# A change to a kernel

A Trainium2 kernel in raw Bass. Each change is traced through the code before it is run; then its result is given, and at the end why.

## The inputs

From the reference program:

~~~python
D_MODEL = 1024
BATCH = 1
SEQ = 512
DEPTH = 2
ROPE_THETA = 10000.0
QBLOCK = 128
NORM_EPS = 1e-6
NEG_INF = -1e30
MLA_HEADS = 8
MLA_Q_LORA = 384
MLA_KV_LORA = 256
MLA_NOPE = 64
MLA_ROPE = 32
MLA_V = 64
SWA_HEADS = 8
SWA_KV_HEADS = 2
SWA_HD = 64
SWA_WINDOW = 128
DIFF_HEADS = 4
DIFF_HD = 64
FOX_HEADS = 8
FOX_HD = 64
FORGET_BIAS_MEAN = 3.0
EVEN_WIDTH = MLA_HEADS * MLA_V + SWA_HEADS * SWA_HD
ODD_WIDTH = DIFF_HEADS * 2 * DIFF_HD + FOX_HEADS * FOX_HD
EVEN_SPLITS = [MLA_Q_LORA, MLA_KV_LORA, MLA_ROPE, SWA_HEADS * SWA_HD,
               SWA_KV_HEADS * SWA_HD, SWA_KV_HEADS * SWA_HD, EVEN_WIDTH]
ODD_SPLITS = [DIFF_HEADS * 2 * DIFF_HD, DIFF_HEADS * 2 * DIFF_HD, DIFF_HEADS * 2 * DIFF_HD,
              FOX_HEADS * FOX_HD, FOX_HEADS * FOX_HD, FOX_HEADS * FOX_HD, FOX_HEADS, ODD_WIDTH]
EVEN_IN = sum(EVEN_SPLITS)
ODD_IN = sum(ODD_SPLITS)
DEPTH_2 = 1
HEAD_DIM = D_MODEL // 16
NSA_HEADS = 6
NSA_KV_GROUPS = 2
CMP_BLOCK = 32
CMP_STRIDE = 16
def setup_inputs(seed=0):
    out = dict(first_inputs(seed))
    for name, value in second_inputs(seed + 1).items():
        if name != "x":
            out[name + "_2"] = value
    return out
def setup_inputs(seed=0):
    import zlib
    import numpy as np
    out = dict(_drawn_inputs(seed))
    spreads = {}
    factors = {'b_ada': 2.783,
     'g_pre': 4.689,
     'g_post': 5.957,
     'ev_q_norm': 8.0,
     'ev_kv_norm': 8.0,
     'ev_sinks': 8.0,
     'od_subln': 8.0,
     'cmp_pos_2': 8.0,
     'w_ck1_2': 4.346,
     'w_ck2_2': 4.326,
     'hg_norm_w_2': 5.814,
     'rel_bias_2': 4.435}
    for name, (base, spread) in spreads.items():
        noise = np.random.default_rng([zlib.crc32(name.encode()), seed]).standard_normal(out[name].shape)
        drawn = base * np.exp(spread * noise) if base else spread * noise
        out[name] = jnp.asarray(drawn.astype(out[name].dtype))
    for name, factor in factors.items():
        out[name] = (out[name] * factor).astype(out[name].dtype)
    return out
~~~

## The kernel

This version passes the check below. Parts that the changes do not touch are left out, as marked.

~~~python
from contextlib import ExitStack
import math
import numpy as np
import concourse.bass as bass
from concourse import mybir
F32 = mybir.dt.float32
ALU = mybir.AluOpType
ACT = mybir.ActivationFunctionType
AX = mybir.AxisListType
P = 128
D = 1024
S = 512
# ... lines 13 to 16 left out
NH = 8
MN = 64
MQ = MN + RD
DH = 4
# ... lines 21 to 72 left out
def next_input(L, i):
    return [("hT", L, i, 0), ("hT", L, i, 1)]
# ... lines 75 to 82 left out
FILLERS = [
    [(("w", "gate0", 0), []), (("w", "gate0", 1), [])]
    + [(("ada", *STRIP_CHUNKS[0]), [("adas", *STRIP_CHUNKS[0])])]
    + [part for now, then, gate in zip(STRIP_CHUNKS, STRIP_CHUNKS[1:], GATES) for part in
       ((("w",) + gate[:-1], [gate]), (("ada", *then), [("adas", *then)]), (("w",) + gate[:-1], [strip_sum(now)]))]
    + [
       (("wo", 0, 0), []),
       (("wo", 0, 1), finish_tile(0, 0)[:3] + [strip_sum((1, 5))] + finish_tile(0, 0)[3:] + finish_tile(0, 1)
        + next_input(1, 0) + finish_tile(0, 2) + next_input(1, 1))],
    [(("w", "gate1", 0), [("gate1", 0, i) for i in range(2, T)]),
     (("w", "ff"), [("ff",)]),
     (("w", "fq"), [("fq", m) for m in range(4)]),
     (("w", "fk"), [("fk", m) for m in range(4)]),
     (("w", "fv"), [("fv", i) for i in range(T)]),
     (("w", "gate1", 1), [("gate1", 1, i) for i in range(T)]),
     (("wo", 1, 0), []),
     (("wo", 1, 1), finish_tile(1, 0) + finish_tile(1, 1) + next_input(2, 0) + finish_tile(1, 2))],
    [(("w", "nz"), [("nz", i) for i in range(1, T)]),
     (("w", "sbqk"), [("sbq", 0), ("sbq", 1), ("sbk", 0), ("sbk", 1)]),
     (("w", "sbvz"), [("sbvz", i) for i in range(T)]),
     (("w", "hf"), [("hf", m) for m in range(3)]),
     (("w", "hz"), [("hz", i) for i in range(T)]),
     (("w", "hq"), [("hq", m) for m in range(3)]),
     (("w", "hi"), [("hi", i) for i in range(T)]),
     (("wo", 2, 0), []),
     (("wo", 2, 1), heads_ahead(0) + heads_ahead(1) + heads_ahead(2)[:3])],
]
# ... lines 110 to 116 stand in the diff
    counts, done = [], []
    for n, steps in SPREAD[L]:
        mine, names = names[:n], names[n:]
        ends, total = [], 0
        for t in mine:
            total += UNITS.get(t[0], KT)
            ends.append((total, t))
        at = 0
        for k in range(1, steps + 1):
            upto = total * k // steps
            counts.append(upto - at)
            done.append([t for e, t in ends if at < e <= upto])
            at = upto
    assert not names
    return counts, done
def pr_plan():
    jobs, chunks = [], []
    def chunk(name, names):
        if name not in chunks:
            chunks.append(name)
        jobs.extend(names)
# ... lines 138 to 143 stand in the diff
            jobs.extend(next_input(L + 1, i))
    def fillers(L):
        for name, tiles in FILLERS[L]:
            chunk(name, tiles)
    jobs.append(("cols",))
    for c in range(4):
        if c == 3:
            jobs.extend(("hT", 0, k) for k in range(HT_FIRST))
        chunk(("ada", 0, c), [("adas", 0, c)])
        jobs.append(("adac", 0, c))
    jobs.extend(("hT", 0, k) for k in range(HT_FIRST, KT))
    chunk(("w", "cq"), [("cq", i) for i in range(T)])
    chunk(("w", "ckv"), [("ckv", i) for i in range(T)])
    jobs.append(("relrow", 0))
    jobs.append(("relrow", 1))
    chunk(("w", "sq"), [("sq", 0)] + [("cqT", i) for i in range(T)] + [("sq", 1)] + [("ckvT", i) for i in range(T)]
          + [("sqT", 0), ("sq", 2), ("sqT", 1), ("sq", 3), ("sqT", 2)])
    for w, t in (("uq", "mqT"), ("ukv", "mkT")):
        u = []
        for i in range(T + 1):
            if i < T:
                u += [(w, i, 0), (w, i, 1)]
            if (w, i) == ("uq", 0):
                u.append(("sqT", T - 1))
# ... lines 168 to 170 left out
    def with_transposes(a, b, ahead=()):
        u = []
        for i in range(T):
            if i == T - 1:
                u.extend(ahead)
            u.append((a, i))
            if i >= 1:
                u.append((b, i - 1))
        return u + [(b, T - 1)]
    chunk(("w", "skv"), with_transposes("skv", "skT")[:-1])
    jobs.append(("gate0", 0, 0))
    jobs.append(("skT", T - 1))
    fillers(0)
    last_tile(0)
    chunk(("w", "dq"), with_transposes("dq", "dqT", next_input(1, T - 1)))
    chunk(("w", "dk"), with_transposes("dk", "dkT"))
    chunk(("w", "dv"), [("dv", i) for i in range(T)])
    jobs.extend([("gate1", 0, 0), ("gate1", 0, 1)])
    fillers(1)
    last_tile(1)
    chunk(("w", "kvc"), [("vs", i) for i in range(T - 1)] + next_input(2, T - 1)
          + [("kc",), ("vc",), ("ks",), ("vs", T - 1)])
    chunk(("w", "kw"), [("kw",)] + [("vwg", i) for i in range(T)])
# ... lines 194 to 200 stand in the diff
            jobs.append(("kbT", c))
        if c == 0:
            jobs.extend([("ye", 2, 1), ("mE", T - 1, 0), ("mE", T - 1, 1), ("st", 0), ("ye", T - 1, 0)])
            continue
        if c < T - 1:
            jobs.append(("st", c))
        jobs.extend([("y", 2, c - 2, 1) if c > 1 else ("ye", T - 1, 1), ("mT", 2, c - 1, 0), ("y", 2, c - 1, 0)])
    jobs.extend([("y", 2, T - 2, 1), ("mT", 2, T - 1, 0), ("y", 2, T - 1, 0), ("y", 2, T - 1, 1)])
    chunk_end[("wo", 2, 0)] = chunk_end[("wo", 2, 1)] = len(jobs)
    return jobs, chunks, chunk_end
SIDE_BY_SIDE = ("swa", "cmp", "sel", "win")
def row_halves(n):
    return [h + n // 2 * r for h in range(n // 2) for r in range(2)]
def attention_plan(L):
    groups = []
    if L == 0:
        for i in range(T):
            groups.append(("mla", i, [[("mla", h, i)] for h in range(NH)]))
            groups.append(("swa", i, [[("swa", h, i)] for h in row_halves(NH)]))
    elif L == 1:
        groups += [("dif", i, [[("dif", 2 * h, i), ("dif", 2 * h + 1, i)] for h in range(DH)]) for i in range(T)]
        groups += [("fox", i, [[("fox", h, i)] for h in range(NH)]) for i in range(T)]
    else:
# ... lines 224 to 230 left out
    for c in chunks:
        if c[0] == "ada" and c[1:] in STRIP_CHUNKS:
            slots[c] = kept["ada"]
            continue
        if c[0] == "wo" and c[1] == 0:
            slots[c] = kept["gate", c[2]]
            continue
        slots[c] = turn % RING
        turn += 1
        if c[:2] == ("w", "gate0"):
            kept["gate", c[2]] = slots[c]
            kept["ada"] = turn % RING
    return slots
WCOLS = KT * 512
SIG_CLAMP = 44.0
NP = 4
HG_EARLY = (75, 82)
LOOK = 2
STICK_LOOK = 3
_CONSTS = ["cos_head", "sin_head", "cos_lat", "sin_lat", "causal", "strict", "window", "ident",
           "levels", "cmp_ok", "onehot_r"]
def two_block_kernel(nc, A, C, out):
    jobs, chunks, chunk_end = pr_plan()
# ... lines 254 to 259 stand in the diff
        b = turn[few] % (2 if few else 8)
        turn[few] += 1
        per_bank[b] += 1
        bank_of.append(b)
        nth.append(per_bank[b])
    with ExitStack() as ctx:
        def sb(name, shape):
            return ctx.enter_context(nc.sbuf_tensor(name, shape, F32))
        def bank(name):
            return ctx.enter_context(nc.psum_tensor(name, [P, 512], F32))
        def sem(name):
            return ctx.enter_context(nc.semaphore(name))
        PR = [bank(f"PR{i}") for i in range(2)]
        SCB = ctx.enter_context(nc.psum_tensor("SC", [P, 1024], F32))
        PTB = ctx.enter_context(nc.psum_tensor("PT", [P, 1024], F32))
        SC = [SCB[:, 0:512], SCB[:, 512:1024]]
        PT = [PTB[:, 0:512], PTB[:, 512:1024]]
        GB = [v[:, :].rearrange("p (r n) -> p r n", r=2) for v in (SCB, PTB)]
        OB = [bank(f"OB{i}") for i in range(2)]
        JB = PR + SC + PT + OB
        ring = sb("ring", [P, RING, WCOLS])
        x = sb("x", [P, T, D])
        hT = sb("hT", [P, KT, S])
        tok = sb("tok", [P, T, D])
# ... lines 284 to 311 left out
        sink = sb("sink", [P, 2, NH])
# ... lines 313 to 319 left out
        rsum = sb("rsum", [P, 16, NH])
        nmax = sb("nmax", [P, 16, NH])
        esink = sb("esink", [P, 16, NH])
        fbias = sb("fbias", [NH, 1])
# ... lines 324 to 339 left out
        a0 = carve([("mqT", (NH, S), MQ), ("mkT", (NH, S), MQ), ("mV", (T, NH * MN), P),
                    ("sqT", (4, S), P), ("skT", (S,), P), ("sV", (T, P), P), ("krr", (T, RD), P),
                    ("cqT", (3, S), P), ("ckvT", (2, S), P)])
        a1 = carve([("dqT", (DH, S), P), ("dkT", (DH, S), P), ("dV", (T, 512), P),
                    ("fqT", (NH, S), MN + 2), ("fkT", (NH, S), MN + 2), ("fV", (T, 512), P)])
        a2 = carve([("nqT", (3, S), P), ("ksT", (S,), P), ("kwT", (S,), P), ("vs", (T, P), P),
# ... lines 346 to 348 left out
                    ("gates", (T, 18), P), ("kcT", (NC,), P), ("vc", (NG, MN), NC),
# ... lines 350 to 393 left out
        frow = arena[0:NH, 16384:16896]
        nfrow = arena[0:NH, 16896:17408]
# ... lines 396 to 407 left out
        frow_in = sem("frow_in")
# ... lines 409 to 415 left out
        pool_seq = sem("pool_seq")
# ... lines 417 to 431 left out
        frow_s = sem("frow_s")
# ... lines 433 to 449 left out
        ob_free = sem("ob_free")
# ... lines 451 to 465 left out
        plan = [attention_plan(L) for L in range(3)]
        s_no, v_no, g_no, last_v = {}, {}, {}, {}
        s_units, v_units = [], []
        for L in range(3):
            for g, (kind, i, vus) in enumerate(plan[L]):
# ... lines 471 to 476 left out
                g_no[L, g] = len(g_no)
# ... lines 478 to 505 left out
        def score_operands(su):
# ... lines 507 to 517 left out
            if kind == "dif":
                r = 64 * (h % 2)
                return (a1["dqT"][r:r + 64, h // 2, q], a1["dkT"][r:r + 64, h // 2, 0:nk],
                        causal[:, tail], MN ** -0.5, nk)
            if kind == "fox":
                return a1["fqT"][:, h, q], a1["fkT"][:, h, 0:nk], causal[:, tail], 1.0, nk
            r, m = 64 * (h // HPG), h % HPG
            if kind == "cmp":
                return a2["nqT"][r:r + 64, m, q], a2["kcT"][r:r + 64, 0:blocks_seen(i)], a2["B"][:, h, S - nk + CB - 1::CS], 1.0, blocks_seen(i)
# ... lines 527 to 531 left out
        def value_blocks(su):
# ... lines 533 to 538 left out
            if kind == "dif":
                return [a1["dV"][:, k, (h // 2) * P:(h // 2) * P + P] for k in range(i + 1)]
            if kind == "fox":
                return [a1["fV"][:, k, h * 64:h * 64 + 64] for k in range(i + 1)]
# ... lines 543 to 558 left out
        def banks_back(eng, name):
            for b in range(2, 8):
                last = [q for q in range(prn[name] + 1) if bank_of[q] == b][-1]
                eng.wait_ge(pr_free[b], nth[last])
# ... lines 563 to 567 left out
        OFF1 = {n: o for n, o in zip(("dq", "dk", "dv", "fq", "fk", "fv", "ff", "gate"),
# ... lines 569 to 571 left out
        def chunk_parts(name):
# ... lines 573 to 589 left out
            at = {"cq": (ev, 0, 384), "ckv": (ev, 384, 288), "sq": (ev, 672, 512), "skv": (ev, 1184, 256),
                  "kvc": (w2, 384, 512), "kw": (w2, 896, 274), "nz": (w2, 1170, 384),
# ... lines 592 to 604 left out
        for name in (("gate0", 0, 0), ("gate1", 0, 0), ("gate1", 0, 1), ("nz", 0)):
# ... lines 606 to 613 left out
        def rows(ap, n, at=0):
            return bass.AP(ap.tensor, ap.offset + at, [[0, P], [1, n]])
        one = nc.dram_tensor("rel_row", [NSH, 640], F32, kind="Internal").ap()
        scr = nc.dram_tensor("rel_rows", [NSH, P, 640], F32, kind="Internal").ap()
        block = ctx.enter_context(nc.Block())
        @block.sync
        def _(sp):
            for n, c in enumerate(chunks):
                earlier = [o for o in chunks[:n] if slot[o] == slot[c]]
                if earlier:
                    sp.wait_ge(pr_done, chunk_end[earlier[-1]])
                if c == ("w", "gate0", 0):
                    used(sp, ("ukv", T - 1, 1))
                    sp.dma_start(bgate, rows(A["b_ada"], D, 2 * D)).then_inc(row_in, 16)
                    sp.dma_start(gpost, rows(A["g_post"], D)).then_inc(row_in, 16)
                    drained(sp, ("relrow", 1))
                    sp.dma_start(one, relrow).then_inc(rel_out, 16)
                if c == ("ada", 1, 4):
                    drained(sp, ("adag", 0, 1))
                    sp.dma_start(bgate, rows(A["b_ada"], D, ADA + 2 * D)).then_inc(row_in, 16)
                    sp.dma_start(gpost, rows(A["g_post"], D, D)).then_inc(row_in, 16)
                for where, src in chunk_parts(c)[2]:
                    if isinstance(where, tuple):
                        dst = w_view[c][:, :, where[0] * P + where[1] * MN:where[0] * P + where[1] * MN + MN]
# ... lines 638 to 643 stand in the diff
                if c == ("w", "kw"):
                    sp.wait_ge(rep_out, 16)
                    sp.wait_ge(ob_free, g_no[1, len(plan[1]) - 1] + 1)
                    sp.dma_start(a2["B"], bass.AP(scr.tensor, scr.offset + P - 1,
                                                  [[639, P], [640 * P, NSH], [1, S]])).then_inc(rel_in, 16)
            sp.wait_ge(ob_free, len(g_no))
            sp.dma_start(lng, rows(A["ln_g_2"], D)).then_inc(ln_in, 16)
            sp.dma_start(lnb, rows(A["ln_b_2"], D)).then_inc(ln_in, 16)
            for i in range(T - 1):
                sp.wait_ge(x_s, 2 * T + i + 1)
                sp.dma_start(out[0, i * P:i * P + P, :], x[:, i, :]).then_inc(y_out, 16)
            for h in range(2):
                w = slice(512 * h, 512 * h + 512)
                sp.wait_ge(out_s, h + 1)
                sp.dma_start(out[0, S - P:S, w], x[:, T - 1, w]).then_inc(y_out, 16)
            sp.wait_ge(y_out, 16 * (T + 1))
        @block.tensor
        def _(pe):
            count = [0]
            def begin(name):
                p = prn[name]
                assert p == count[0], (name, p, count[0])
                count[0] += 1
                if nth[p] > 1:
# ... lines 668 to 688 left out
            FEATURE = {"fq": P, "fk": P, "ff": NH, "sbq": P, "sbk": P, "hf": P, "hq": P}
            WIDTH = {"nz": 384, "hi": 384, "hz": 384}
# ... lines 691 to 701 left out
            def tile_matmuls(name):
                kind = name[0]
                if kind in ("mT", "hT"):
                    L, i, g = name[1:]
                    if kind == "mT" and g == 0:
                        pe.wait_ge(ob_free, g_no[L, 2 * i + 1 if L == 0 else T + i] + 1)
# ... lines 708 to 713 left out
                if kind == "mE":
                    i, g = name[1:]
                    if g == 0:
                        pe.wait_ge(ob_free, g_no[2, 3 * T + i] + 1)
# ... lines 718 to 776 left out
            def whole_tile(name):
                for _ in tile_matmuls(name):
                    pass
# ... lines 780 to 786 left out
            def attention(L):
                def values(v):
                    L_, g, j, sus = v_units[v]
                    su = sus[-1]
                    ob = OB[g_no[L, g] % 2]
                    if j == 0 and g_no[L, g] >= 2:
                        pe.wait_ge(ob_free, g_no[L, g] - 1)
# ... lines 794 to 808 left out
                for r, (v, (_, g, j, sus), new) in enumerate(steps(L)):
                    for s in new:
                        if s_units[s][2] == ("fox", 0, 0):
                            drained(pe, ("fv", T - 1))
                            pe.wait_ge(frow_in, 32 * NH)
# ... lines 814 to 828 left out
                        pe.wait_ge(pt_ev[v % 2], v // 2)
                    n = score_operands(su)[4]
                    nb = -(-n // P)
                    for b in range(nb):
                        w = min(P, n - b * P)
                        tr = pe.transpose(PT[v % 2][0:w, b * P:b * P + P], pb[:, s % NP, b * P:b * P + w],
                                          ident[:, :])
                    tr.then_inc(pt_done, 1)
                    filler(more - more // 2)
                    if not first:
                        values(v - 1)
                    first = False
                values(v)
            def mixed_late(i):
                b = begin(("mT", 2, i, 0))
                pe.wait_ge(hof, i + 1)
                for k in range(EARLY, KT):
                    tr = pe.transpose(b[:, (k - EARLY) * P:(k - EARLY + 1) * P], tok[:, i, k * P:k * P + P], ident[:, :])
                tr.then_inc(pr_done, 1)
            def result_late(i, h):
                freed(pe, ("mT", 2, i, 0))
                W = weights(("wo", 2, h))
                b = begin(("y", 2, i, h))
                for k in range(EARLY, KT):
# ... lines 853 to 862 stand in the diff
                    for name in next_input(L + 1, i):
                        whole_tile(name)
            pe.wait_ge(v_in, 16 * N_V)
            b = begin(("cols",))
            pe.transpose(b[:, 0:77], vrows[:, :], ident[0:77, 0:77]).then_inc(pr_done, 1)
            pe.wait_ge(pool_seq, 1)
            pe.wait_ge(cond_s, 1)
            for c in range(4):
                if c == 3:
                    make_hT(upto=HT_FIRST)
                W = weights(("ada", 0, c))
                b = begin(("adas", 0, c))
                w = P // STRIPS
                for k in range(KT):
                    j = k % STRIPS
                    mm = pe.matmul(b[w * j:w * j + w, :], cond[:, k:k + 1].to_broadcast([P, w]), W[:, k, :],
                                   start=(k < STRIPS), stop=(k >= KT - STRIPS))
                mm.then_inc(pr_done, 1)
                freed(pe, ("adas", 0, c))
                b = begin(("adac", 0, c))
                for m in range(4):
                    mm = pe.matmul(b[:, m:m + 1], (d1, d2)[c % 2][:, m * P:m * P + P], pick[:, :],
                                   start=True, stop=True)
                mm.then_inc(pr_done, 1)
# ... lines 887 to 894 left out
            pe.wait_ge(pool_seq, 2)
# ... lines 896 to 930 left out
            def roped(name, n, nt, tile):
                W = weights(("w", name[0]))
                for i in range(T + 1):
                    if name[0] == "dq" and i < T:
                        if i == T - 1:
                            for job in next_input(1, i):
                                whole_tile(job)
# ... lines 938 to 940 left out
                    if i == T and name[0] == "skv":
                        whole_tile(("gate0", 0, 0))
# ... lines 943 to 946 left out
            banks_back(pe, ("skT", T - 1))
# ... lines 948 to 954 left out
            whole_tile(("gate1", 0, 0))
            whole_tile(("gate1", 0, 1))
            banks_back(pe, ("gate1", 0, 1))
            attention(1)
            last_tile(1)
            W = weights(("w", "kvc"))
            for i in range(T - 1):
                input_ready(2, i)
                token_major(("vs", i), W, i, 384, P)
            for job in next_input(2, T - 1):
                whole_tile(job)
            input_ready(2, T - 1)
            for n, name in enumerate((("kc",), ("vc",), ("ks",))):
                feature_major(name, W, n * P)
            token_major(("vs", T - 1), W, T - 1, 384, P)
            pe.wait_ge(l2_in, 16 * N_L2)
            W = weights(("w", "kw"))
            feature_major(("kw",), W, 0)
            for i in range(T):
                token_major(("vwg", i), W, i, P, 146)
            W = weights(("w", "nq"))
            for m in range(3):
                feature_major(("nq", m), W, m * P)
            for n, name in (("k", "ckh"), ("v", "cvh")):
                W = weights(("w", f"c{n}1"))
# ... lines 980 to 985 stand in the diff
            for g in range(NG):
# ... lines 987 to 995 stand in the diff
                t = slice(c * P, c * P + P)
                pe.wait_ge(yr_s, c + 1)
                if c < T - 1:
                    transposes(("kbT", c), [kb[c][:, m, :] for m in range(3)])
                def level_products(m):
                    n = c * HP + m
                    G, y = GB[n % 2], Y[c]
                    if n >= 2:
                        pe.wait_ge(gc_s, n - 1)
                    halves = [slice(MN * r, MN * r + MN) for r in range(2)]
                    for l in range(GW // HB):
                        for b in range(P // HB):
                            u = slice(HB * b, HB * b + HB)
                            for r, q in enumerate(halves):
                                if l < GW // HB - 1:
                                    k_, q_ = y[l][q, m, u], y[l][q, m, u]
                                else:
                                    k_, q_ = a2["key"][q, c, m, u], a2["hq"][q, c, m, u]
                                pe.matmul(G[u, r, HB * l:HB * l + HB], k_, q_, start=True, stop=True)
                    for j in range(2):
                        for r, q in enumerate(halves):
                            u = slice(64 * j, 64 * j + HB)
                            pe.matmul(G[u, r, GW:GW + HB], y[5][q, m, u], y[5][q, m, 64 * j + HB:64 * j + 64],
# ... lines 1019 to 1052 left out
                if c == 0:
                    whole_tile(("ye", 2, 1))
                    pe.wait_ge(ob_free, len(g_no))
                else:
                    if c < T - 1:
                        chunk_state()
                    if c == 1:
                        whole_tile(("ye", T - 1, 1))
# ... lines 1061 to 1064 left out
                if c == 0:
                    for g in range(2):
                        whole_tile(("mE", T - 1, g))
# ... lines 1068 to 1071 left out
                if c == 0:
                    whole_tile(("ye", T - 1, 0))
# ... lines 1074 to 1081 left out
        def _(act):
# ... lines 1083 to 1123 left out
            def input_half(L, i):
                t = slice(i * P, i * P + P)
                if L == 1:
                    act.wait_ge(mod_s, 2)
                b = take(act, ("hT", L, i, 0))
                if L == 2:
                    ins = copy(hT[:, 0:4, t], heads(b[:, :]))
                else:
                    for k in range(4):
                        ins = act.activation(hT[:, k, t], b[:, k * P:k * P + P], ACT.Identity, scale=acol[:, k:k + 1],
                                             bias=modc[:, k:k + 1])
                        if k < 3:
                            link(ins)
                release(ins, ("hT", L, i, 0))
# ... lines 1138 to 1142 left out
                w = P if g else 4 * P
                release(copy(tok[:, i, 4 * P * g:4 * P * g + w], b[:, 0:w]), ("mE", i, g))
            def result_half(L, i):
                b = take(act, ("y", L, i, 0))
                release(copy(tok[:, i, 0:512], b[:, :]), ("y", L, i, 0))
            def residual_chain(L, i):
                c = slice(6 + i % 2, 7 + i % 2)
                for n in range(2 - L):
                    yield
                    hear(po_v, "po_v")
                    link(act.activation(rr[:, c], rv[:, c], ACT.Ln))
                    say(act.activation(rr[:, c], rr[:, c], ACT.Exp, scale=-0.5), po_e, "po_e")
                    for _ in range(3):
                        yield
            def tile_done(name):
                kind = name[0]
                if kind in ("gate0", "gate1"):
                    exp_neg(name, 512)
                elif kind in ("nz", "hz"):
                    exp_neg(name, 384)
                elif kind == "sbvz":
                    exp_neg(name, 256)
                elif kind == "ff":
# ... lines 1166 to 1176 stand in the diff
                    link(copy(a1["fqT"][0:MN, 2 * m, :], b[0:MN, :], MN ** -0.5))
                    release(copy(a1["fqT"][0:MN, 2 * m + 1, :], b[MN:P, :], MN ** -0.5), name)
                elif kind in ("sbq", "sbk"):
                    b = take(act, name)
                    release(copy(a2[kind][:, name[1], :], b[:, :], MN ** -0.5 if kind == "sbq" else 1.0), name)
                elif kind == "hq":
                    b = take(act, name)
                    release(copy(a2["hq"][:, :, name[1], :], heads(b[:, :])), name)
                elif kind == "hf":
                    chains.append(forget_tile(name[1]))
                elif kind == "mE":
                    mixed_ahead(*name[1:])
                elif kind == "mT" and name[3] == 0:
                    mixed_half(*name[1:3])
                elif kind == "hT" and name[3] == 0:
                    input_half(*name[1:3])
                elif kind == "y" and name[3] == 0:
                    result_half(*name[1:3])
                elif kind == "y":
                    chains.append(residual_chain(*name[1:3]))
            chains = []
            def forget_tile(m):
                key, u = a2["key"][:, :, m, :], a2["b"][:, m, :]
# ... lines 1200 to 1209 left out
            def attention(L):
# ... lines 1211 to 1229 left out
                for r_, (v, (_, g, j, sus), new) in enumerate(steps(L)):
# ... lines 1231 to 1238 left out
                    for s in new:
# ... lines 1240 to 1242 left out
                        row = g_no[L, sg] % 16
# ... lines 1244 to 1305 left out
                for j in range(2):
                    u = slice(64 * j, 64 * j + HB)
                    link(copy(w[u, :, 64 * j + HB:64 * j + 64], G[u, :, GW:GW + HB]))
                link(copy(w[0:64, :, 64:P], G[0:64, :, GW + HB:GW + HB + 64]))
                act.wait_ge(gs_s, n + 1)
                for b in range(P // HB):
                    u = slice(HB * b, HB * b + HB)
                    ins = copy(w[u, :, u], gs[n % 2][u, :, :])
                    if b < P // HB - 1:
                        link(ins)
                give(ins, gc_s, n + 1)
            def norm_square(i):
                n = slice(6 + i % 2, 7 + i % 2)
                hear(mean_s, "mean_s")
                say(act.activation(tok[:, i, :], ybuf2[:, i % 2, :], ACT.Square, bias=lam[:, n], accum_out=ss[:, 0:1]),
                    sq_s, "sq_s")
            def norm_factor(i):
                n = slice(6 + i % 2, 7 + i % 2)
                hear(po_v, "po_v")
                link(act.activation(rr[:, n], rv[:, n], ACT.Ln))
                say(act.activation(rr[:, n], rr[:, n], ACT.Exp, scale=-0.5), po_e, "po_e")
            def mixed_late(i):
                b = take(act, ("mT", 2, i, 0))
                release(copy(hT[:, EARLY:KT, i * P:i * P + P],
# ... lines 1330 to 1335 stand in the diff
                        pass
                result_half(L, i)
                for n in LEFT[L]:
                    input_half(L + 1, n)
                freed(act, ("y", L, i, 1))
                say(act.activation(stage[:, 0:D], tok[:, i, :], ACT.Square, accum_out=ss[:, 0:1]), sq_s, "sq_s")
                rsqrt()
                if L == 0:
                    rsqrt()
            nc.scalar.preload_act_table_set("natural_log_exp_and_others")
            act.dma_start(ident[:, :], C["ident"]).then_inc(v_in, 16)
            at = 0
            for src in (A["c"], A["b_ada"][0:1, 0:2 * D], A["b_ada"][1:2, 0:2 * D], A["g_pre"],
                        A["ev_q_norm"], A["ev_kv_norm"], A["cmp_pos_2"][0]):
                n = int(np.prod(src.shape)) // P
                act.dma_start(vrows[at:at + n, :], bass.AP(src.tensor, src.offset, [[P, n], [1, P]])).then_inc(v_in, 16)
                at += n
            act.dma_start(x[:, :, :], A["x"][0].rearrange("(i p) d -> p i d", p=P)).then_inc(x_in, 16)
            act.wait_ge(exp_b, 1)
            say(act.activation(cond[:, :], cond[:, :], ACT.Exp, scale=-1.0), exp_c, "exp_c")
            act.dma_start(onehot_r, C["onehot_r"]).then_inc(oh_in, 16)
            act.dma_start(tbl[0:32, :], A["rel_bias_2"]).then_inc(oh_in, 16)
            for dst, name in ((cosh_, "cos_head"), (sinh_, "sin_head"), (cosl, "cos_lat"), (sinl, "sin_lat")):
                act.dma_start(dst[:, :, :], C[name].rearrange("(i p) d -> p i d", p=P)).then_inc(c_in, 16)
            act.dma_start(causal[:, :], C["causal"]).then_inc(c_in, 16)
            act.dma_start(window[:, :], C["window"]).then_inc(c_in, 16)
            act.dma_start(sink[:, 0, :], rows(A["ev_sinks"], NH)).then_inc(c_in, 16)
# ... lines 1363 to 1404 left out
            for n in ("dq", "dk"):
                for i in range(T):
                    if n == "dq" and i == 2:
                        input_half(1, T - 1)
                    b = take(act, (n + "T", i))
                    release(copy(a1[n + "T"][:, :, i * P:i * P + P], heads(b[:, :])), (n + "T", i))
            for i in range(T):
                b = take(act, ("dv", i))
                release(copy(a1["dV"][:, i, :], b[:, :]), ("dv", i))
# ... lines 1414 to 1418 left out
            act.wait_ge(ob_free, g_no[1, len(plan[1]) - 1] + 1)
# ... lines 1420 to 1427 left out
            input_half(2, T - 1)
# ... lines 1429 to 1454 left out
            tile_done(("nz", 0))
# ... lines 1456 to 1486 left out
        def _(pool):
# ... lines 1488 to 1492 left out
            pool.memset(ones[:, :], 1.0).then_inc(pool_seq, 1)
            pool.wait_ge(pool_seq, 1)
            pool.memset(tbl[32:33, :], NEG).then_inc(pool_seq, 1)
            pool.wait_ge(pv_done, last_v[0, len(plan[0]) - 1] + 1)
            drained(pool, ("adag", 1, 1))
            pool.memset(a1["fqT"][MN:MN + 2, :, :], 1.0).then_inc(pool_seq, 1)
            pool.memset(a1["fkT"][MN:MN + 2, :, :], 1.0).then_inc(pool_seq, 1)
# ... lines 1500 to 1539 left out
            nsa = [g for g, e in enumerate(plan[2]) if e[0] != "sb"][-1]
# ... lines 1541 to 1555 left out
        def _(dve):
# ... lines 1557 to 1609 left out
            def input_half(L, i):
                t = slice(i * P, i * P + P)
                b = take(dve, ("hT", L, i, 1))
                if L == 2:
                    ins = dve.tensor_copy(hT[:, 4:8, t], b[:, :].rearrange("p (j t) -> p j t", j=4))
                else:
                    for k in range(4, KT):
                        ins = ts(hT[:, k, t], b[:, (k - 4) * P:(k - 3) * P], acol[:, k:k + 1], ALU.mult,
                                 modc[:, k:k + 1], ALU.add)
                        if k < KT - 1:
                            link(ins)
                release(ins, ("hT", L, i, 1))
# ... lines 1622 to 1697 left out
            def tile_done(name):
# ... lines 1699 to 1716 left out
                elif kind == "ff":
                    b = take(dve, name)
                    link(ts(d1[0:NH, :], b[0:NH, :], fbias[:, 0:1], ALU.add))
                    say(stt(d2[0:NH, :], d1[0:NH, :], -1.0, d1[0:NH, :], ALU.mult, ALU.min), ff_b, "ff_b")
                    hear(ff_a, "ff_a")
                    link(stt(d3[0:NH, :], d1[0:NH, :], 0.0, d2[0:NH, :], ALU.min, ALU.subtract))
                    release(dve.tensor_tensor_scan(frow, d3[0:NH, :], d3[0:NH, :], 0.0, ALU.add, ALU.bypass), name)
                    say(ts(nfrow, frow, -1.0, ALU.mult), frow_s, "frow_s")
                elif kind == "fk":
                    b = take(dve, name)
                    link(dve.tensor_copy(a1["fkT"][0:MN, 2 * i, :], b[0:MN, :]))
                    release(dve.tensor_copy(a1["fkT"][0:MN, 2 * i + 1, :], b[MN:P, :]), name)
                elif kind == "fv":
                    b = take(dve, name)
                    release(dve.tensor_copy(a1["fV"][:, i, :], b[:, :]), name)
                elif kind == "nz":
# ... lines 1733 to 1749 left out
                elif kind == "hT" and i == 1:
                    input_half(*name[1:3])
# ... lines 1752 to 1780 left out
            def finish_group(L, g, part=0):
                kind, i, vus = plan[L][g]
                no = g_no[L, g]
                dve.wait_ge(pv_done, last_v[L, g] + 1)
                ob, row = OB[no % 2], no % 16
                if kind in ("mla", "swa", "fox"):
                    den = rsum[:, row, :]
                    if kind == "swa":
                        link(tt(fr[:, 0:NH], den, esink[:, row, :], ALU.add))
                        den = fr[:, 0:NH]
                    link(dve.reciprocal(fr[:, 0:NH], den))
                    o = d1[:, :].rearrange("p (h d) -> p h d", h=NH)
                    link(tt(o, ob[:, :].rearrange("p (h d) -> p h d", h=NH), widen(fr[:, 0:NH], MN), ALU.mult))
                    dst = tok[:, i, 0:512] if kind == "mla" else tok[:, i, 512:1024]
                    give(tt(dst, dst, d1[:, :], ALU.mult), ob_free, no + 1)
                elif kind == "dif" and part == 0:
                    link(dve.reciprocal(fr[:, 0:DH], rsum[:, row, 0:NH:2]))
# ... lines 1798 to 1804 left out
                elif kind == "dif":
# ... lines 1806 to 1810 left out
                    give(tt(dst, dst, d1[:, :], ALU.mult), ob_free, no + 1)
                elif kind == "sb":
                    dst = tok[:, i, 384:640]
                    give(tt(dst, dst, ob[:, 0:256], ALU.mult), ob_free, no + 1)
                else:
# ... lines 1816 to 1820 left out
                    if br == 0:
                        give(tt(acc.rearrange("p (h d) -> p h d", h=NSH), o3, widen(fr[:, 0:NSH], MN), ALU.mult), ob_free, no + 1)
                    else:
                        o = d2[:, 0:384].rearrange("p (h d) -> p h d", h=NSH)
                        link(tt(o, o3, widen(fr[:, 0:NSH], MN), ALU.mult))
                        if br == 1:
                            give(tt(acc, acc, d2[:, 0:384], ALU.add), ob_free, no + 1)
                        else:
                            link(tt(acc, acc, d2[:, 0:384], ALU.add))
                            dst = tok[:, i, 0:384]
                            give(tt(dst, dst, acc, ALU.mult), ob_free, no + 1)
            def attention(L):
# ... lines 1833 to 1843 left out
                def finish_weights(v, g, sus):
                    s = s_no[sus[-1]]
                    n = score_operands(sus[-1])[4]
                    row = g_no[L, g] % 16
# ... lines 1848 to 1854 left out
                    if sus[-1][0] == "cmp":
                        dve.wait_ge(p_done, s + 1)
                        give(tt(pb[:, s % NP, 0:n], pb[:, s % NP, 0:n], a2["cmpok"][:, plan[L][g][1], 0:n], ALU.mult),
# ... lines 1858 to 1865 left out
                for r_, (v, (_, g, j, sus), new) in enumerate(steps(L)):
# ... lines 1867 to 1871 left out
                    for s in new:
                        _, sg, su, _ = s_units[s]
                        _, _, mask, scale, n = score_operands(su)
                        row, c = g_no[L, sg] % 16, su[1]
# ... lines 1876 to 1880 left out
                        elif s >= 2:
                            dve.wait_ge(p_done, s - 1)
                        z = masked_scores(s, n)
                        if su[0] == "sb":
                            give(tt(z, SC[s % 2][:, 0:n], mask, ALU.add), masked, s + 1)
                            stick_tail()
                            pending.append(s)
                            continue
                        start = sink[:, 1, c:c + 1] if su[0] == "swa" else 3.0e38
                        give(dve.tensor_tensor_reduce(out=z, in0=SC[s % 2][:, 0:n], in1=mask, scale=-scale,
                                                      scalar=start, op0=ALU.add, op1=ALU.min,
                                                      accum_out=nmax[:, row, c:c + 1]), masked, s + 1)
                    if new and new[-1] == len(s_units) - 1:
                        stick_tail()
                    if r_ == 0:
                        finish_weights(v, g, sus)
                    finish_gates()
                    if r_ and not stick_end:
                        close_behind(v - 1)
                    if r_ < len(schedule[L][1]):
                        for name in schedule[L][1][r_]:
                            tile_done(name)
                close_behind(v)
                finish_group(L, len(plan[L]) - 1)
# ... lines 1905 to 1910 stand in the diff
                        pass
                result_half(L, i)
                for n in LEFT[L]:
                    input_half(L + 1, n)
                hear(sq_s, "sq_s")
                rsqrt(ss[:, 0:1], 1, D, EPS)
                link(stt(yb, yb, rr[:, 0:1], grows[L][:, :], ALU.mult, ALU.mult))
                say(tt(x[:, i, :], x[:, i, :], yb, ALU.add), x_s, "x_s")
                if L == 0:
                    square_sum(i)
                    normalise_tile(i)
            b = take(dve, ("cols",))
            release(dve.tensor_copy(cols[:, :], b[:, 0:77]), ("cols",))
            say(ts(cond[:, :], cT[:, :], -CLAMP, ALU.max), exp_b, "exp_b")
            hear(exp_c, "exp_c")
            link(ts(cond[:, :], cond[:, :], 1.0, ALU.add))
            link(dve.reciprocal(cond[:, :], cond[:, :]))
            say(tt(cond[:, :], cT[:, :], cond[:, :], ALU.mult), cond_s, "cond_s")
            link(dve.tensor_reduce(pick[:, :], ident[:, ::P // STRIPS], AX.X, ALU.add))
            def first_sums(c):
                b = take(dve, ("adas", 0, c))
                release(dve.tensor_copy((d1, d2)[c % 2][:, :], b[:, :]), ("adas", 0, c))
            first_sums(0)
            dve.wait_ge(x_in, 16)
# ... lines 1935 to 1970 left out
            for i in range(T):
                if i >= 2:
                    used(dve, ("sqT", i - 2))
                b = take(dve, ("sq", i))[:, :].rearrange("p (n w) -> p n w", n=NH)
                u, w = rope(None, b, NH, MN, cosh_[:, i, :], sinh_[:, i, :])
# ... lines 1976 to 2007 left out
            for n in ("dq", "dk"):
                for i in range(T):
                    if i >= 2:
                        used(dve, (n + "T", i - 2))
                    if n == "dq" and i == 2:
                        input_half(1, T - 1)
                    b = take(dve, (n, i))[:, :].rearrange("p (n w) -> p n w", n=NH)
                    if n == "dk" and i < 2:
                        used(dve, ("dqT", i + 2))
                    u, w = rope(None, b, NH, MN, cosh_[:, i, :], sinh_[:, i, :])
                    release(tt(rtok[:, i % 2, :].rearrange("p (n w) -> p n w", n=NH), u, w, ALU.add), (n, i))
# ... lines 2019 to 2027 left out
            input_half(2, T - 1)
# ... lines 2029 to 2057 left out
            b = take(dve, ("kcT",))
            link(dve.tensor_copy(a2["kcT"][0:MN, :], b[0:MN, 0:NC]))
            release(dve.tensor_copy(a2["kcT"][MN:P, :], b[0:MN, NC:2 * NC]), ("kcT",))
            for g in range(NG):
                b = take(dve, ("vcT", g))
                release(dve.tensor_copy(a2["vc"][:, g, :], b[0:NC, 0:MN]), ("vcT", g))
            tile_done(("nz", 0))
# ... lines 2065 to 2208 left out
~~~

## The check

Each version is built for the chip and then run in the instruction-level simulator with its race detector on. The run must end, and the outputs must be finite and agree with the reference within bounds. A version can fail by a data race, a semaphore race, a deadlock, NaN or inf, wrong values, a read of memory that it has not written, or a refusal by the build. The simulator fills memory that was never written with NaN and refuses most reads of bytes that still belong to an earlier tile. The race detector takes semaphore waits and drains, with what follows from them, as order. Queue order serves between TensorE's matmuls and transposes, except in the row-tile case below; on another engine it does not order a compute instruction's write after an earlier compute instruction's read, whatever the distance. It also counts as data races, when nothing orders them, two engines on one PSUM bank and 32-partition quadrant, reads included; two matmuls from different row tiles of one tiling mode into one bank and quadrant; and two Pool instructions in which different Q7 cores both read or both write the same 16 partitions, the cores being counted from each operand's start partition. A wait on an engine's compute instruction covers its earlier compute instructions. Most reads of SBUF or PSUM bytes last written under another tensor's name are refused, padding included.

## Change 1, to the kernel above

~~~diff
--- before.py
+++ after.py
@@ -110,7 +110,7 @@
 HT_FIRST = 4
 STRIPS = 4
 SPREAD = [[(4, 5)] + [(3, 4)] * 6 + [(5, 9), (2, 1), (4, 10), (2, 1), (2, 9), (2, 5)], [(15, 15), (4, 12), (4, 8), (2, 1), (2, 5), (2, 1), (2, 1), (2, 5)], [(21, 65), (4, 13), (2, 1), (2, 3), (2, 1), (2, 3), (2, 1), (1, 1)]]
-LEFT = [(2,), (1, 2)]
+READY, LEFT = [(), (1,)], [(2,), (2,)]
 UNITS = {"adac": 1, "adas": 2, "adag": 1, "mT": 1, "hT": 1, "mE": 1, "ye": EARLY}
 def filler_schedule(L):
     names = [t for _, tiles in FILLERS[L] for t in tiles]
@@ -138,6 +138,8 @@
         chunk_end[name] = len(jobs)
     chunk_end = {}
     def last_tile(L):
+        for i in READY[L]:
+            jobs.extend(next_input(L + 1, i))
         jobs.extend(finish_tile(L, T - 1))
         chunk_end[("wo", L, 0)] = chunk_end[("wo", L, 1)] = len(jobs)
         for i in LEFT[L]:
@@ -194,7 +196,7 @@
     chunk(("w", "nq"), [("nq", m) for m in range(3)])
     chunk(("w", "ck1"), [("ckh",)])
     chunk(("w", "cv1"), [("cvh",)])
-    jobs.extend([("kcT",), ("vcT", 0), ("vcT", 1), ("nz", 0)])
+    jobs.extend([("nz", 0), ("kcT",), ("vcT", 0), ("vcT", 1)])
     fillers(2)
     for c in range(T):
         if c < T - 1:
@@ -254,6 +256,7 @@
     prn = {name: n for n, name in enumerate(jobs)}
     beside = {t for L in range(3) for _, tiles in FILLERS[L] for t in tiles}
     beside |= {("gate0", 0, 0), ("gate1", 0, 0), ("gate1", 0, 1), ("nz", 0)}
+    beside |= {t for L in range(2) for i in READY[L] for t in next_input(L + 1, i)}
     bank_of, nth, per_bank, turn = [], [], [0] * 8, [0, 0]
     for name in jobs:
         few = name in beside or name[0] in ("kbT", "st", "mE", "ye") or name[:2] in (("mT", 2), ("y", 2))
@@ -638,6 +641,12 @@
                     else:
                         dst = w_view[c][:, :, where]
                     sp.dma_start(dst, src).then_inc(w_in[slot[c]], 16)
+                if c == ("w", "fv"):
+                    sp.wait_ge(frow_s, 1)
+                    sp.wait_ge(pool_seq, 4)
+                    for h in range(NH):
+                        sp.dma_start(a1["fqT"][MN + 1:MN + 2, h, :], frow[h:h + 1, :]).then_inc(frow_in, 16)
+                        sp.dma_start(a1["fkT"][MN:MN + 1, h, :], nfrow[h:h + 1, :]).then_inc(frow_in, 16)
                 if c == ("w", "fk"):
                     sp.wait_ge(rel_out, 16)
                     sp.dma_start(scr, bass.AP(one.tensor, one.offset, [[640, NSH], [0, P], [1, 640]])).then_inc(rep_out, 16)
@@ -853,10 +862,13 @@
                     mm = pe.matmul(b[:, :], hT[:, k, i * P:i * P + P], W[:, k, :], start=(k == EARLY), stop=(k == KT - 1))
                 mm.then_inc(pr_done, 1)
             def last_tile(L):
-                pe.wait_ge(ob_free, g_no[L, len(plan[L]) - 1] + 1)
                 pe.wait_ge(masked, sum(e[0] <= L for e in s_units))
                 for r in range(2):
                     pe.wait_ge(pt_ev[r], (sum(e[0] <= L for e in v_units) + 1 - r) // 2)
+                for i in READY[L]:
+                    for name in next_input(L + 1, i):
+                        whole_tile(name)
+                pe.wait_ge(ob_free, g_no[L, len(plan[L]) - 1] + 1)
                 for name in finish_tile(L, T - 1):
                     whole_tile(name)
                 for i in LEFT[L]:
@@ -980,6 +992,7 @@
                 pe.wait_ge(blk_s, 1 if n == "k" else 2)
                 b = begin((name,))
                 contract(b[:, 0:NG * NC], lambda k: W[:, k, :], lambda k: blk[n][:, k, :], 16).then_inc(pr_done, 1)
+            whole_tile(("nz", 0))
             drained(pe, ("cvh",))
             b = begin(("kcT",))
             pe.matmul(b[0:MN, 0:NG * NC], a2["ck2"], a2["hk"], start=True, stop=True).then_inc(pr_done, 1)
@@ -987,9 +1000,8 @@
                 b = begin(("vcT", g))
                 pe.matmul(b[0:NC, 0:MN], a2["hv"][:, g * NC:g * NC + NC], a2["cv2"],
                           start=True, stop=True).then_inc(pr_done, 1)
-            whole_tile(("nz", 0))
             pe.wait_ge(rel_in, 16)
-            banks_back(pe, ("nz", 0))
+            banks_back(pe, ("vcT", 1))
             attention(2)
             pe.wait_ge(masked, len(s_units))
             for c in range(T):
@@ -1166,11 +1178,6 @@
                     act.wait_ge(ff_b, 1)
                     link(act.activation(d2[0:NH, :], d2[0:NH, :], ACT.Exp))
                     say(act.activation(d2[0:NH, :], d2[0:NH, :], ACT.Ln, bias=1.0), ff_a, "ff_a")
-                    act.wait_ge(frow_s, 1)
-                    act.wait_ge(pool_seq, 4)
-                    for h in range(NH):
-                        act.dma_start(a1["fqT"][MN + 1:MN + 2, h, :], frow[h:h + 1, :]).then_inc(frow_in, 16)
-                        act.dma_start(a1["fkT"][MN:MN + 1, h, :], nfrow[h:h + 1, :]).then_inc(frow_in, 16)
                 elif kind == "fq":
                     m = name[1]
                     b = take(act, name)
@@ -1330,6 +1337,8 @@
                              b[:, 0:384].rearrange("p (j t) -> p j t", j=KT - EARLY)), ("mT", 2, i, 0))
             def last_tile(L):
                 i = T - 1
+                for n in READY[L]:
+                    input_half(L + 1, n)
                 mixed_half(L, i)
                 for chain in chains:
                     for _ in chain:
@@ -1905,6 +1914,8 @@
             def last_tile(L):
                 i = T - 1
                 yb = tok[:, i, :]
+                for n in READY[L]:
+                    input_half(L + 1, n)
                 mixed_half(L, i)
                 for chain in chains:
                     for _ in chain:
~~~

### Trace

1. Hunks in order.
- `READY, LEFT`: layer 1 takes input tile 1 out of `LEFT` and into `READY`.
- `pr_plan.last_tile`: READY jobs precede `finish_tile(L, T - 1)`.
- Job list: `("nz", 0)` now precedes `kcT`, `vcT 0`, `vcT 1`.
- `beside`: the READY jobs join the two-bank rotation.
- SP at chunk `("w","fv")`: waits on `frow_s` and `pool_seq`, then 16 row DMAs into `fqT`/`fkT`, adding to `frow_in`.
- PE `last_tile`: `ob_free` wait after the READY tiles.
- PE: `whole_tile(("nz", 0))` before the `cvh` drain; `banks_back` names `("vcT", 1)`.
- ACT `ff`: two waits and 16 DMAs removed.
- ACT and DVE `last_tile`: `input_half` for READY comes first.

2. SP row DMAs: can SP wait for itself? `sp.wait_ge(frow_s, 1)` needs DVE's `ff`, which needs chunk `("w","ff")`. Chunk order is gate1 0, ff, fq, fk, fv, and the fv weights are issued above the new block. `pool_seq` 4 needs layer 0's last `pv_done` and `adag 1 1`, both of layer 0. Chunks held back are gate1 1 and later, which PE needs only after fv. No cycle is found.

3. Count and bytes. Eight heads times two DMAs times 16 is 256; PE waits `32 * NH` = 256. Rows 65 of `fqT` and 64 of `fkT` were set by Pool's memsets, covered by `pool_seq` 4. ACT and DVE write rows 0:64 only, so the partitions are disjoint. `nfrow` is written by the instruction that raises `frow_s`, and `frow` by an earlier one on the same engine. The operands are SBUF to SBUF, one partition each, legal on SP.

4. Removed ACT waits: did they order anything else? The next printed ACT work, `fq`, writes `fqT[0:MN]`. Layer 0 readers of those bytes are PE matmuls older than the `pr_done` taken for `fq`. DVE's read of `d2[0:NH]` after `ff_a` was formerly before ACT's next step; no printed ACT write to `d2` follows. Closed as far as the lines go.

5. READY tile in layer 1. SPREAD[1] holds 33 names and 48 rounds. With four names per `finish_tile`, the tail is (4,8) tile 0, (2,1)+(2,5) tile 1, (2,1) `next_input(2, 0)`, (2,1)+(2,5) tile 2. Tile 0's `y` ends seven rounds before the round of `hT 2 0`. Tile 1's `y` is followed by 1+1+5 = 7 rounds before `last_tile`. ACT's chain for L=1 has four yields. So tile 1's residual has as much room as tile 0's had. DVE's chain is left out, but the spacing is no shorter.

6. Banks of the READY tiles: `few` gives 0 and 1, which attention does not use, so the late `ob_free` wait protects nothing they touch. `begin` waits for `y 1 2 0` and `y 1 2 1` to be released. ACT's `result_half` releases the first in `tile_done`. DVE's branch for the second is left out; a release only in a later chain step would be a cycle, but no printed line says so. `hT` columns 128:256 were last read by `y 1 1`, older on PE.

7. The `nz` move. PE now fills nz 0, then kcT, vcT 0, vcT 1. DVE's printed order is unchanged: take kcT, take vcT 0, take vcT 1, then `tile_done(("nz", 0))`. Does any of the three share nz's bank? `begin` waits for the previous user of the bank when `nth[p] > 1`. The banks have to be counted.

8. Eight-bank rotation, jobs before kcT:
- cols 1; adas/adac 8; hT 8: 17.
- cq 4, ckv 4, relrow 2: 27. sq chunk 15: 42.
- uq 8, sqT 1, ukv 8: 59, plus the transposes `mqT` and `mkT`, whose lines are left out. One per tile gives 8, two give 16, the same modulo 8. With 16: 75.
- skv and skT 8: 83. `finish_tile(0, 3)` 4, `LEFT[0]` 2: 89.
- dq with input 10, dk 8, dv 4: 111.
- `finish_tile(1, 3)` 4, `LEFT[1]` now 2: 117.
- kvc 3+2+4: 126. kw and vwg 5: 131. nq 3: 134. ckh, cvh: 136.
So kcT takes 136 % 8 = 0, vcT 0 bank 1, vcT 1 bank 2. Before the change `LEFT[1]` gave two more: banks 2, 3, 4, clear of the two-bank pair.

9. Two-bank rotation before nz 0: gate0 1, fillers of layer 0 4+18+5+2+4+2+2+2 = 39, gate1 2, fillers of layer 1 33, READY 2. Sum 77, so nz 0 is on bank 77 % 2 = 1. It is in the same bank as vcT 0, and directly before it there.

10. Follow the queues. kcT on bank 0 needs only earlier users of bank 0 (ahead of it in every queue), so DVE takes it. PE then reaches `begin(("vcT", 0))` and waits for the release of nz 0. DVE stands at `take(dve, ("vcT", 0))`, waiting for that matmul. DVE's `tile_done(("nz", 0))` lies two takes further on. If DVE has any part in releasing nz 0's bank, neither moves: a cycle.

11. Who releases nz 0? ACT calls `exp_neg(name, 384)`; its body and DVE's `elif kind == "nz":` body are left out. The printed `cond` path clamps on DVE (`exp_b`), exponentiates on ACT (`exp_c`) and finishes on DVE. `sbvz` also goes through `exp_neg(name, 256)`, with the v part of the bank not copied there, which fits DVE reading these banks. If ACT alone clamps, reads and releases, the tile is freed without DVE and the order works. The printed lines lean toward DVE taking part.

12. `banks_back(pe, ("vcT", 1))` covers all jobs up to vcT 1, so nothing is lost for banks 2..7 before `attention(2)`. DVE's `take` of a lower job number after higher ones is harmless, since `pr_done` only grows.

13. Weighing. The SP move and the READY tile trace cleanly. The shift of two jobs puts vcT 0 in nz 0's bank while DVE still serves vcT 0 before nz 0. Forecast: PE and DVE stop on each other at vcT 0, a deadlock on every schedule, unless the unprinted `exp_neg` frees the bank from ACT alone.

Verdict before the run: it deadlocks (chance of passing: 36 in 100).

### Result

The version deadlocked.

~~~text
DeadlockException: Deadlock detected!
simulate(): machine quiescent with 17 timeline(s) still parked — deadlock:
  Core 0: PE waits for ACT, ACT waits for DVE, DVE waits for PE.
  Core 0: PE is stuck at I-3155 (Matmult, kernel.py:1001): pr_free1 (Sem102) is 55 and must be >= 56. ACT I-7033 (Activation, kernel.py:1111) would add 1, but comes 74 instructions after I-6889, where ACT is stuck; 30 more instructions would add to it.
  Core 0: ACT is stuck at I-6889 (Activation, kernel.py:1125): sil_c (Sem139) is 20 and must be >= 21. DVE I-10401 (TensorScalarPtr, kernel.py:1585) would add 1, but comes 4 instructions after I-10395, where DVE is stuck; 11 more instructions would add to it.
  Core 0: DVE is stuck at I-10395 (TensorCopy, kernel.py:2074): pr_done (Sem100) is 215 and must be >= 216. PE I-3155 (Matmult, kernel.py:1001) would add 1, but PE is stuck at it; 60 more instru
~~~

## Trying a fix

Steps 9 and 10 found it: PE's 1001 waits for `pr_free1` 56, `nz 0`'s release; ACT needs DVE's `sil_c` 21; DVE awaits `pr_done` 216, `vcT 0`. The last line is cut. DVE must serve `nz 0` before `vcT 0`; after `kcT` keeps PE's `cvh` wait in front.

~~~diff
--- before.py
+++ after.py
@@ -2070,8 +2070,8 @@
             link(dve.tensor_copy(a2["kcT"][0:MN, :], b[0:MN, 0:NC]))
             release(dve.tensor_copy(a2["kcT"][MN:P, :], b[0:MN, NC:2 * NC]), ("kcT",))
+            tile_done(("nz", 0))
             for g in range(NG):
                 b = take(dve, ("vcT", g))
                 release(dve.tensor_copy(a2["vc"][:, g, :], b[0:NC, 0:MN]), ("vcT", g))
-            tile_done(("nz", 0))
             finish_gates()
             attention(2)
~~~

`kcT` is on bank 0 and needs nothing from `nz 0`, so DVE passes it, serves `nz 0` with ACT and frees bank 1 before it asks for `vcT 0`. `banks_back` up to `vcT 1` on bank 2 also covers the earlier DVE copies. The risk is a scratch hazard in the left-out `nz` body, or a later race that the deadlock hid; both look smaller than the chance of a clean run. Chance of passing: 83 in 100.

The patched version deadlocked.

~~~text
DeadlockException: Deadlock detected!
simulate(): machine quiescent with 14 timeline(s) still parked — deadlock:
  Core 0: PE waits for ACT, ACT waits for DVE, DVE waits for PE.
  Core 0: PE is stuck at I-3155 (Matmult, kernel.py:1001): pr_free1 (Sem102) is 55 and must be >= 56. ACT I-7033 (Activation, kernel.py:1111) would add 1, but comes 71 instructions after I-6896, where ACT is stuck; 30 more instructions would add to it.
  Core 0: ACT is stuck at I-6896 (EventSemaphore, just before kernel.py:1264): masked (Sem155) is 128 and must be >= 129. DVE I-11716 (ISA, kernel.py:1899) would add 1, but comes 7 instructions after I-10398, where DVE is stuck; 87 more instructions would add to it.
[cut]
~~~

### A second try, on top of the first

The first patch fell short. ACT now gets past the `sil_c` wait and stops in front of 1264 for `masked` 129, but PE's `pr_free1` is still 55: DVE's early `tile_done` did not get `nz 0` released. Likely the release comes in `finish_gates()`, called inside `attention(2)`, and DVE has `vcT 0` to take first. The rest of the message is cut. So reordering DVE's calls cannot serve; `vcT 0` must not share a bank with `nz 0`. One name fewer in `LEFT[1]` moved `kcT`, `vcT 0`, `vcT 1` from 138 to 136 in the rotation, from banks 2, 3, 4 to 0, 1, 2. Two turns skipped before `kcT` give 2, 3, 4 again. DVE's first order is restored, and PE's early `nz 0` stays.

~~~diff
--- before.py
+++ after.py
@@ -261,4 +261,6 @@
     for name in jobs:
         few = name in beside or name[0] in ("kbT", "st", "mE", "ye") or name[:2] in (("mT", 2), ("y", 2))
+        if name == ("kcT",):
+            turn[few] += 2
         b = turn[few] % (2 if few else 8)
         turn[few] += 1
@@ -2070,8 +2072,8 @@
             link(dve.tensor_copy(a2["kcT"][0:MN, :], b[0:MN, 0:NC]))
             release(dve.tensor_copy(a2["kcT"][MN:P, :], b[0:MN, NC:2 * NC]), ("kcT",))
-            tile_done(("nz", 0))
             for g in range(NG):
                 b = take(dve, ("vcT", g))
                 release(dve.tensor_copy(a2["vc"][:, g, :], b[0:NC, 0:MN]), ("vcT", g))
+            tile_done(("nz", 0))
             finish_gates()
             attention(2)
~~~

None of the three tiles now waits for `nz 0`, which may stay held until attention as in the passing kernel. The earlier users of banks 2, 3 and 4 are `vwg 3`, `nq 0` and `nq 1`, likely released before DVE takes `kcT`. `banks_back` up to `vcT 1` covers all three again, and no eight-bank job follows. What remains is a race in layer 2 that the stop hid. Chance of passing: 88 in 100.

The patched version passed the check.

The run confirms that the early `nz 0`, the READY tile and the SP row DMAs hold once `vcT 0` leaves bank 1; it was not run on a chip. That `finish_gates()` frees `nz 0` remains a guess at left-out lines. The first try's reading of `tile_done` was such a guess too, and its run refuted it. The second try's sentence that reordering DVE's calls cannot serve is not shown: the first try moved only `tile_done`, while the `finish_gates()` call printed in the diff stayed behind the `vcT` takes, and moving that call as well was not tried. The patch cures the fault and takes back no line of the change. It only skips two turns of the eight-bank rotation.

## Why change 1 failed

The rule comes from `begin` and the message: a bank's next user waits for its previous user's release, so no engine that the release depends on may wait for the next user's matmul first.

The order of the printed calls does not settle this. In the first try DVE called `tile_done(("nz", 0))` before it took `vcT 0`, and the bank was still not free. Part of the work on `nz 0` that leads to its release comes after that call, perhaps in `finish_gates()`, which DVE calls after the `vcT` takes and again inside `attention(2)`. Which engine performs the release is not printed.

Before the change two things protected these lines. `nz 0` was the last of the four on PE, and `kcT`, `vcT 0` and `vcT 1` were on banks 2, 3 and 4, clear of the two-bank pair. The move of `nz 0` and the shift of two jobs together removed both. A chip would hang too, since these are real semaphore waits.

The trace in hindsight. The forecast was right. Steps 8 to 10 decided it, with step 7 giving the queue orders.

The message bears out the counts, and with them the 16 transposes for `mqT` and `mkT`, which step 8 had to assume.

Step 11 rested on the left-out `exp_neg` and `nz` bodies. The result settles its doubt in one direction: ACT waits on `sil_c` from DVE, so ACT alone does not free the tile. The first try adds that the tile is not free even when DVE's call for it has run. The patched version keeps the READY tile and the SP row DMAs, which closes the doubts of steps 2, 4 and 6.

To carry over. When a change moves a tile in one engine's order, or shifts a bank rotation by a few jobs, recount which bank each neighbouring tile gets. For each shared bank, find where the earlier user is really released, which may be later than the call that serves it, and check that no engine on the way there waits on the later user first.
